# A change to a kernel

A Trainium2 kernel in Tile for eight cores. Each change is traced through the code before it is run; then its result is given, and at the end why.

## The inputs

From the reference program:

~~~python
D_MODEL = 2048
BATCH = 1
SEQ = 256
DEPTH = 1
MIX_WIDTH = D_MODEL
ATTN_WIDTH = MIX_WIDTH // 2
N_ATTN_HEADS = 8
HEAD_DIM = ATTN_WIDTH // N_ATTN_HEADS
ROT_DIM = HEAD_DIM // 4
ROPE_THETA = 500000.0
MOBA_BLOCK = 256
MOBA_TOPK = 3
Q_CHUNK = 32
REC_WIDTH = MIX_WIDTH - ATTN_WIDTH
N_REC_BLOCKS = 16
REC_BLOCK_DIM = REC_WIDTH // N_REC_BLOCKS
CONV_WIDTH = 4
RGLRU_C = 8.0
IN_COLS = 3 * ATTN_WIDTH + 2 * REC_WIDTH
D_FF = ((8 * D_MODEL // 3 + 127) // 128) * 128
FFN_HALF = 0.5
EPS = 1e-6
kernel_name = "macaron_moba_rglru_hybrid_layer"
_drawn_inputs = setup_float32
def setup_float32(seed: int = 0) -> dict:
    key = jax.random.key(0)
    ks = jax.random.split(key, 32)
    f32 = jnp.float32
    L = DEPTH
    def nrm(k, shape, scale):
        return jax.random.normal(k, shape, f32) * scale
    def gain(k, n):
        return 1.0 + 0.05 * jax.random.normal(k, (L, n), f32)
    a0 = jax.random.uniform(ks[13], (L, REC_WIDTH), f32, 0.9, 0.999)
    return {
        "x": nrm(ks[0], (BATCH, SEQ, D_MODEL), 1.0),
        "ffn1_pre_g": gain(ks[1], D_MODEL),
        "ffn1_w_gate_up": nrm(ks[2], (L, D_MODEL, 2 * D_FF), D_MODEL ** -0.5),
        "ffn1_w_down": nrm(ks[3], (L, D_FF, D_MODEL), D_FF ** -0.5),
        "ffn1_post_g": gain(ks[4], D_MODEL),
        "mix_pre_g": gain(ks[5], D_MODEL),
        "w_in": nrm(ks[6], (L, D_MODEL, IN_COLS), D_MODEL ** -0.5),
        "conv_w": nrm(ks[7], (L, CONV_WIDTH, REC_WIDTH), CONV_WIDTH ** -0.5),
        "conv_b": nrm(ks[8], (L, REC_WIDTH), 0.01),
        "rg_w_a": nrm(ks[9], (L, N_REC_BLOCKS, REC_BLOCK_DIM, REC_BLOCK_DIM), REC_BLOCK_DIM ** -0.5),
        "rg_b_a": nrm(ks[10], (L, REC_WIDTH), 0.01),
        "rg_w_x": nrm(ks[11], (L, N_REC_BLOCKS, REC_BLOCK_DIM, REC_BLOCK_DIM), REC_BLOCK_DIM ** -0.5),
        "rg_b_x": nrm(ks[12], (L, REC_WIDTH), 0.01),
        "rg_lambda": jnp.log(a0) - jnp.log1p(-a0),
        "attn_out_g": gain(ks[14], ATTN_WIDTH),
        "rec_out_g": gain(ks[15], REC_WIDTH),
        "w_out": nrm(ks[16], (L, MIX_WIDTH, D_MODEL), MIX_WIDTH ** -0.5),
        "mix_post_g": gain(ks[17], D_MODEL),
        "ffn2_pre_g": gain(ks[18], D_MODEL),
        "ffn2_w_gate_up": nrm(ks[19], (L, D_MODEL, 2 * D_FF), D_MODEL ** -0.5),
        "ffn2_w_down": nrm(ks[20], (L, D_FF, D_MODEL), D_FF ** -0.5),
        "ffn2_post_g": gain(ks[21], D_MODEL),
    }
def setup_float32(seed=0):
    import zlib
    import numpy as np
    out = dict(_drawn_inputs(seed))
    spreads = {}
    factors = {'conv_b': 3.109, 'rg_b_a': 42.243, 'rg_b_x': 26.089, 'ffn2_post_g': 3.493}
    for name, (base, spread) in spreads.items():
        noise = np.random.default_rng([zlib.crc32(name.encode()), seed]).standard_normal(out[name].shape)
        drawn = base * np.exp(spread * noise) if base else spread * noise
        out[name] = __import__('jax').numpy.asarray(drawn.astype(out[name].dtype))
    for name, factor in factors.items():
        out[name] = (out[name] * factor).astype(out[name].dtype)
    return out
def setup_inputs():
    return {k: jnp.asarray(v).astype(jnp.bfloat16) for k, v in setup_float32(0).items()}
~~~

## The kernel

This version passes the check below.

~~~python
import numpy as np
import ml_dtypes
from contextlib import ExitStack
import concourse.bass as bass
from concourse import mybir
C8 = ("core_a", "core_b", "hbm")
BF = mybir.dt.bfloat16
F32 = mybir.dt.float32
I32 = mybir.dt.int32
ACT = mybir.ActivationFunctionType
ALU = mybir.AluOpType
AX = mybir.AxisListType
ENG = mybir.EngineType
EPS = 1e-6
GROUPS = [list(range(8))]
def input_shard_spec():
    return {
        "ffn1_w_down": (None, C8, None),
        "ffn2_w_down": (None, C8, None),
        "w_out": (None, None, C8),
        "conv_w": (None, None, C8),
        "conv_b": (None, C8),
        "rg_w_a": (None, C8, None, None),
        "rg_b_a": (None, C8),
        "rg_w_x": (None, C8, None, None),
        "rg_b_x": (None, C8),
        "rg_lambda": (None, C8),
        "attn_out_g": (None, C8),
        "rec_out_g": (None, C8),
    }
def _consts():
    cb = np.zeros((128, 576), np.float32)
    cb[:, 0:128] = 1.0 / 2048
    q = np.arange(128)
    cb[:, 128:256] = np.where(q[None, :] > q[:, None], -1e30, 0.0)
    for m in range(16):
        cb[m + 16, 256 + m] = -1.0
        cb[m, 256 + 16 + m] = 1.0
    for p in range(128):
        cb[p, 288 + p % 16] = 1.0
        cb[p, 304 + 8 * (p % 16) + 7] = 1.0
    for c in range(8):
        cb[c, 440 + c:568:8] = 1.0
    cb[:, 570:572] = 1.0 / 1024
    cs = np.zeros((32, 512), np.float32)
    inv = 500000.0 ** (-np.arange(0, 32, 2, dtype=np.float32) / np.float32(32))
    ang = np.arange(256, dtype=np.float32)[None, :] * inv.astype(np.float32)[:, None]
    cs[:, 0:256] = np.concatenate([np.cos(ang), np.cos(ang)], 0)
    cs[:, 256:512] = np.concatenate([np.sin(ang), np.sin(ang)], 0)
    t = np.arange(128) // 8
    ct = ((t[:, None] == t[None, :]) / 2048.0).astype(np.float32)
    return cb.astype(ml_dtypes.bfloat16), cs, ct
def kernel(tc, ins, outs):
    nc = tc.nc
    V, S, T, G, Y = nc.vector, nc.scalar, nc.tensor, nc.gpsimd, nc.sync
    pid = nc.sync.partition_id()
    cb_np, cs_np, ct_np = _consts()
    cb_d = nc.inline_tensor(cb_np, name="cbf16")
    cs_d = nc.inline_tensor(cs_np, name="cossin")
    ct_d = nc.inline_tensor(ct_np, name="ctok")
    with ExitStack() as es:
        es.enter_context(tc.manual_schedule(engines={ENG.PE, ENG.Activation, ENG.DVE, ENG.Pool}))
        wp = es.enter_context(tc.sbuf_pool(name="wts", bufs=1))
        cp = es.enter_context(tc.sbuf_pool(name="cst", bufs=1))
        ap = es.enter_context(tc.sbuf_pool(name="act", bufs=1))
        sp = es.enter_context(tc.sbuf_pool(name="scr", bufs=2))
        pp = es.enter_context(tc.psum_pool(name="ps", bufs=1))
        ep = tc.alloc_tile_pool(name="early", bufs=1)
        def bank(tag, dt=F32):
            return pp.tile([128, 512 if dt == F32 else 1024], dt, tag=tag, bufs=3, name="bk" + tag)
        def sbank(dt=F32):
            return pp.tile([128, 512 if dt == F32 else 1024], dt, tag="s", bufs=2, name="sbk")
        dmas = []
        def wload(out, in_, depth=3):
            d = Y.dma_start(out, in_)
            if len(dmas) >= depth:
                tc.add_manual_dep(
                    d.ins, dmas[-depth].ins.name,
                    mybir.DependencyInfo(mybir.DependencyClass.Sync, mybir.DependencyReason.DATA),
                    reason="few loads in flight",
                )
            dmas.append(d)
            return d
        def lnexp_tables():
            S.add_instruction(mybir.InstLoadActFuncSet(name=nc.get_next_instruction_name(), ins=[], outs=[], act_func_set_id=6))
        vec = lambda n: ins[n].rearrange("o (k p) -> (o k) p", p=128)
        lnexp_tables()
        ident = cp.tile([128, 128], BF, name="ident")
        G.memset(ident[:], 0.0)
        G.affine_select(ident[:], ident[:], pattern=[[-1, 128]], compare_op=ALU.not_equal, fill=1.0, base=0, channel_multiplier=1)
        warm = ep.tile([128, 512], BF, name="warm")
        V.memset(warm[:], 0.0)
        epst = cp.tile([128, 1], F32, name="epst")
        V.memset(epst[:], EPS)
        dumt = cp.tile([128, 1], F32, name="dumt")
        onef = cp.tile([128, 128], F32, name="onef")
        V.memset(onef[:], 1.0)
        def touch(f):
            S.activation(dumt[:], epst[:], f)
        xt = [ep.tile([128, 2048], BF, tag="xt", bufs=2, name="xt") for h in range(2)]
        x0 = ins["x"][0]
        vg = cp.tile([16, 128], BF, name="vg1")
        Y.dma_start(xt[0][:, 0:1024], x0[0:128, 0:1024])
        Y.dma_start(vg[:], vec("ffn1_pre_g"))
        Y.dma_start(xt[0][:, 1024:2048], x0[0:128, 1024:2048])
        GU = {1: [], 2: []}
        def load_gu(n, k):
            W = ins[f"ffn{n}_w_gate_up"][0].rearrange("(k p) (t c) -> p k t c", p=128, t=2)
            wt = wp.tile([128, 1440], BF, tag="wgu", bufs=16, name="wgu")
            w = wt[:, 0:1376].rearrange("p (t c) -> p t c", t=2)
            if n == 1:
                wload(w, W[:, k, :, bass.ds(pid * 688, 688)])
            else:
                for t in range(2):
                    wload(w[:, t], W[:, k, t, bass.ds(pid * 688, 688)], 3)
            GU[n].append(wt)
        def tail_gu(n, k):
            w = GU[n][k]
            (V if n == 1 else G).tensor_copy(w[:, 1376:1440], w[:, 624:688])
        wd = [wp.tile([128, 5, 512], BF, name=f"wd{c}") for c in range(4)]
        wdt = wp.tile([64, 2048], BF, name="wdt")
        V.memset(wdt[0:16, :], 0.0)
        def load_d(n):
            W = ins[f"ffn{n}_w_down"][0]
            wload(wdt[16:64, :], W[640:688, :])
            for c in range(4):
                for j0, j1 in ((0, 3), (3, 5)):
                    wload(wd[c][:, j0:j1], W[128 * j0:128 * j1, 512 * c:512 * c + 512].rearrange("(j p) f -> p j f", p=128))
        xo = ep.tile([32, 2048], BF, name="xo")
        load_gu(1, 0)
        wload(xt[1][:], x0[128:256, :])
        for k in range(1, 16):
            load_gu(1, k)
        load_d(1)
        for h in range(2):
            Y.dma_start(xo[16 * h:16 * h + 16, :], x0[bass.ds(pid * 16 + 128 * h, 16), :])
        win = [wp.tile([128, 16, 128], BF, name=f"win{s}") for s in range(5)]
        WI = ins["w_in"][0].rearrange("(k p) (s c) -> p k s c", p=128, s=5)
        for s in (3, 0, 1, 4, 2):
            for b in range(4):
                wload(win[s][:, 4 * b:4 * b + 4], WI[:, 4 * b:4 * b + 4, s, bass.ds(pid * 128, 128)])
        wout = wp.tile([128, 16, 256], BF, name="wout")
        WO = ins["w_out"][0].rearrange("(k p) c -> p k c", p=128)
        for b in range(4):
            wload(wout[:, 4 * b:4 * b + 4], WO[:, 4 * b:4 * b + 4])
        cb = cp.tile([128, 576], BF, name="cb")
        cs = cp.tile([32, 512], F32, name="cs")
        ct = cp.tile([128, 128], F32, name="ct")
        par = cp.tile([128, 128], BF, name="par")
        G.memset(par[:], 0.0)
        wab = cp.tile([128, 2, 128], BF, name="wab")
        G.memset(wab[:], 0.0)
        for i, n in enumerate(["ffn1_post_g", "mix_pre_g", "mix_post_g", "ffn2_pre_g"]):
            G.dma_start(par[16 * i:16 * i + 16, :], vec(n))
        G.dma_start(par[80:84, :], ins["conv_w"][0])
        for i, n in enumerate(["conv_b", "rg_b_a", "rg_b_x", "rg_lambda", "attn_out_g", "rec_out_g"]):
            G.dma_start(par[84 + i:85 + i, :], ins[n][:, :])
        G.dma_start(cb[:], cb_d[:, :])
        for i, n in enumerate(["rg_w_a", "rg_w_x"]):
            for b in range(2):
                G.dma_start(wab[64 * b:64 * b + 64, i, 64 * b:64 * b + 64], ins[n][0, b])
        G.dma_start(cs[:], cs_d[:, :])
        G.dma_start(ct[:], ct_d[:, :])
        gf8 = cp.tile([8, 256], BF, name="gf8")
        G.dma_start(gf8[:], ins["ffn2_post_g"].rearrange("o (c f) -> (o c) f", c=8))
        ones = cb[:, 0:128]
        mask = cb[:, 128:256]
        rotm = cb[0:32, 256:288]
        sel = cb[:, 288:304]
        spread = lambda c: cb[:, 311 - c:439 - c]
        rep8 = cb[0:8, 440:568]
        onec = cb[:, 570:572]
        def two(shape, dt, name):
            return [ap.tile(shape, dt, name=f"{name}{h}") for h in range(2)]
        recv = [[ap.tile([128, 512], BF, name=f"rv{h}{c}") for c in range(4)] for h in range(2)]
        hAB = [[ap.tile([128, 8, 8, 16], BF, name=f"hAB{h}{i}") for i in range(2)] for h in range(2)]
        hsl = lambda h, k: hAB[h][k // 8][:, :, k % 8, :]
        mg = [two([128, 8, 130], BF, f"mg{i}") for i in range(2)]
        yr = two([128, 256], BF, "yr")
        fin = two([128, 8, 256], BF, "fin")
        shared = [t[:] for hh in recv for t in hh]
        shared += [t[:] for l in (*mg, yr, fin, *hAB) for t in l]
        cc = es.enter_context(tc.collective(replica_groups=GROUPS, shared_outs=shared, sems=40))
        nsem = [0]
        def xfer(out, in_, **kw):
            s = cc.sems[nsem[0]]
            nsem[0] += 1
            inc = cc.remote_dma_broadcast_einops(out, in_, remote_sem=s, **kw)
            cc.wait_inc(s, inc, acquire=[out])
        A2A = "R (S a) f -> S (R a) f"
        def dve_rsqrt(src, shape, tag):
            v, y, p = (sp.tile(shape, F32, tag=tag + x, name="rs" + x) for x in "vyp")
            V.tensor_scalar(v[:], src, EPS, None, ALU.add)
            V.tensor_scalar(y.bitcast(I32)[:], v.bitcast(I32)[:], -0.5, 1597463007.0, ALU.mult, ALU.add)
            V.tensor_tensor(p[:], y[:], y[:], ALU.mult)
            V.tensor_scalar(y[:], y[:], 0.375, None, ALU.mult)
            V.tensor_tensor(p[:], p[:], v[:], ALU.mult)
            V.scalar_tensor_tensor(p[:], p[:], -10.0 / 3.0, p[:], ALU.add, ALU.mult)
            V.scalar_tensor_tensor(y[:], p[:], 5.0, y[:], ALU.add, ALU.mult)
            return y
        def act_rsqrt(src, shape, tag, scale=1.0):
            l = sp.tile(shape, F32, tag=tag, name="lnt")
            S.activation(l[:], src, ACT.Ln, scale=scale, bias=epst[:])
            S.activation(l[:], l[:], ACT.Exp, scale=-0.5)
            return l
        wps = bank("g")
        for _ in range(7):
            T.matmul(wps[:], warm[:, 0:128], warm[:], start=True, stop=True)
        hT = [ep.tile([128, 16, 128], BF, name=f"hT1_{h}") for h in range(2)]
        g1 = cp.tile([128, 16], F32, name="g1")
        def x_in(h, q):
            tp = sbank(BF)
            for k in range(4):
                kk = 4 * q + k
                T.transpose(tp[:, 128 * k:128 * k + 128], xt[h][:, 128 * kk:128 * kk + 128], ident[:])
            V.tensor_tensor(
                hT[h][:, 4 * q:4 * q + 4, :], tp[:, 0:512].rearrange("p (k t) -> p k t", k=4),
                g1[:, 4 * q:4 * q + 4].unsqueeze(2).broadcast_to([128, 4, 128]), ALU.mult)
        vps = sbank(BF)
        T.transpose(vps[:, 0:16], vg[:], ident[0:16, 0:16])
        V.tensor_copy(g1[:], vps[:, 0:16])
        for q in range(4):
            x_in(0, q)
        def gu_mm(n, hs, k, banks):
            tails = GU[n]
            w, hsrc = tails[k][:, 0:1376].rearrange("p (t c) -> p t c", t=2), hs(k)
            st, en = k == 0, k == 15
            b0, b1, b2 = banks
            plan = []
            for t in range(2):
                for j in range(4):
                    o = 256 * t + 128 * (j % 2)
                    plan.append(((b0, b1)[j // 2][:, o:o + 128], w[:, t, 128 * j:128 * j + 128], t == 0 and j % 2 == 0))
            plan.append((b2[:, 0:128], w[:, 0, 512:640], True))
            plan.append((b2[:, 128:256], w[:, 1, 512:640], False))
            items = [(0.067, lambda o=o, lw=lw, f=f: T.matmul(o, lw, hsrc, start=st and f, stop=en, skip_group_check=True))
                     for o, lw, f in plan]
            for kk in ((k - 1,) if 0 < k < 15 else (14, 15) if k else ()):
                items.append((0.067, lambda kk=kk: T.matmul(b2[:, 256:384], tails[kk][:, 1312:1440], hs(kk), start=False, stop=en,
                                                            skip_group_check=True)))
            return items
        def ffn_evict(h, banks, rbc, tanh=False):
            b0, b1, b2 = banks
            hid = ap.tile([128, 6, 128], BF, tag=f"hid{h}", name="hid")
            def glu(g, u, out, parts, cols, mid=None):
                if rbc is not None:
                    gs = sp.tile([128, 256], F32, tag="gs", bufs=3, name="gs")
                    gs = gs[0:parts, 0:cols]
                    if cols == 256:
                        V.tensor_tensor(gs.rearrange("p (j t) -> p j t", j=2), g.rearrange("p (j t) -> p j t", j=2),
                                        rbc[0:parts].unsqueeze(1).broadcast_to([parts, 2, 128]), ALU.mult)
                    else:
                        V.tensor_tensor(gs, g, rbc[0:parts], ALU.mult)
                    g = gs
                if mid is None:
                    th = sp.tile([128, 256], F32, tag="th", bufs=3, name="th")
                    mid = th[0:parts, 0:cols]
                if tanh:
                    S.activation(mid, g, ACT.Tanh, scale=0.5)
                    yield
                    V.scalar_tensor_tensor(mid, mid, 1.0, g, ALU.add, ALU.mult)
                else:
                    S.activation(mid, g, ACT.Silu)
                    yield
                V.tensor_tensor(out, mid, u, ALU.mult)
                yield
            gl = [glu(bk[:, 0:256], bk[:, 256:512], hid[:, 2 * bi:2 * bi + 2, :].rearrange("p j t -> p (j t)"), 128, 256)
                  for bi, bk in ((0, b0), (1, b1))]
            gl.append(glu(b2[:, 0:128], b2[:, 128:256], hid[:, 4, :], 128, 128))
            gl.append(glu(b2[64:128, 256:384], b2[0:64, 256:384], hid[0:64, 5, :], 64, 128))
            next(gl[0])
            for i in range(4):
                if i < 3:
                    next(gl[i + 1])
                next(gl[i])
            return hid
        def down_items(h, hid, c, scale, tag="g"):
            st = {}
            sc = scale if scale is not None else 1.0
            two = c == 3
            cuts = ((0, 256), (256, 512)) if two else ((0, 512),)
            def mm(j):
                if j == 0:
                    st["bk"] = [bank(tag) for _ in cuts]
                for (c0, c1), bk in zip(cuts, st["bk"]):
                    w = wd[c][:, j, c0:c1] if j < 5 else wdt[:, 512 * c + c0:512 * c + c1]
                    hh = hid()[:, j, :] if j < 5 else hid()[0:64, 5, :]
                    T.matmul(bk[:, 0:c1 - c0], hh, w, start=j == 0, stop=j == 5)
            def evict():
                part = sp.tile([128, 512], BF, tag="part", bufs=4, name="part")
                bk = st["bk"]
                act = c % 2 == 1
                if not act or two:
                    V.tensor_scalar(part[:, 0:cuts[0][1]], bk[0][:, 0:cuts[0][1]], sc, None, ALU.mult)
                if act or two:
                    c0 = 256 if two else 0
                    S.activation(part[:, c0:512], bk[-1][:, 0:512 - c0], ACT.Copy, scale=sc)
                xfer(recv[h][c][:], part[:], rearrange=A2A)
            return [(0.28, lambda j=j: mm(j)) for j in range(6)] + [(0, evict)]
        def run(items):
            for _, f in items:
                f()
        queue, held = [], []
        def fill(us):
            while queue and us > 0:
                if queue[0][1] in held:
                    break
                c, f = queue.pop(0)
                f()
                us -= c
        def spin(us):
            bk = sbank()
            for _ in range(int(us / 0.06)):
                T.matmul(bk[:, 0:128], ident[:], ident[:], start=True, stop=True)
        bck = lambda t: t[:].unsqueeze(1).broadcast_to([128, 16, 16])
        bca = lambda col: col.unsqueeze(2).broadcast_to([128, 16, 16])
        def stats(sq, dve):
            ps = sbank()
            for k in range(16):
                T.matmul(ps[:, 0:16], ones, sq[:, 16 * k:16 * k + 16], start=k == 0, stop=k == 15)
            return dve_rsqrt(ps[:, 0:16], [128, 16], "st") if dve else act_rsqrt(ps[:, 0:16], [128, 16], "lnn")
        def norm_chain(fps, fview, gview, oview, gpre, xres, xnew, hout, dve=False):
            sq = sp.tile([128, 256], BF, tag="sq", bufs=3, name="sq")
            S.activation(sq[:], fps, ACT.Square)
            fg = sp.tile([128, 16, 16], F32, tag="fg", name="fg")
            V.tensor_tensor(oview(fg), fview, gview, ALU.mult)
            yield
            r = stats(sq, dve)
            V.tensor_tensor(fg[:], fg[:], bck(r), ALU.mult)
            V.tensor_tensor(xnew[:], fg[:], xres[:], ALU.add)
            sq2 = sp.tile([128, 256], BF, tag="sq", bufs=3, name="sq")
            S.activation(sq2[:], xnew[:].rearrange("p k a -> p (k a)"), ACT.Square)
            hg = sp.tile([128, 16, 16], F32, tag="hg", bufs=2, name="hg")
            V.tensor_tensor(hg[:], xnew[:], bca(gpre), ALU.mult)
            yield
            r2 = stats(sq2, dve)
            hm = sp.tile([128, 16, 16], BF, tag="hm", name="hm")
            for i in range(2):
                V.tensor_tensor(hm[:, 8 * i:8 * i + 8], hg[:, 8 * i:8 * i + 8], r2[:].unsqueeze(1).broadcast_to([128, 8, 16]), ALU.mult)
                xfer(hout[i][:], hm[:, 8 * i:8 * i + 8], repeat="R p k a -> S p R k a")
            yield
        def ffn1_norm(h):
            ps = sbank()
            for k in range(16):
                T.matmul(ps[:, 16 * k:16 * k + 16], recv[h][k // 4][:, 128 * (k % 4):128 * (k % 4) + 128], sel,
                         start=True, stop=True)
            yield from norm_chain(ps[:, 0:256], ps[:, 0:256].rearrange("p (k a) -> p k a", k=16), bca(gpost1[:]),
                                  lambda t: t[:], gmixpre, xres_[h], x1[h], hAB[h])
        def mix_norm(h):
            jr = lambda v: v.rearrange("p (r j) a -> p j r a", j=2)
            ps = sbank()
            for j in range(2):
                T.matmul(ps[:, 128 * j:128 * j + 128], yr[h][:, 128 * j:128 * j + 128], ident[:], start=True, stop=True)
            yield from norm_chain(ps[:, 0:256], ps[:, 0:256].rearrange("p (j r a) -> p j r a", j=2, r=8), jr(bca(gmixpost)),
                                  lambda t: jr(t[:]), g2pre, x1[h], x2[h], hAB[h], h == 1)
        rtok, rbc = [], []
        def x_stats(h):
            ssq = sp.tile([128, 2], F32, tag="ssq", name="ssq")
            for i in range(2):
                xs = xt[h][:, 1024 * i:1024 * i + 1024]
                if h == 1 and i == 1:
                    jv = ep.tile([128, 1024], F32, name="jv")
                    V.scalar_tensor_tensor(jv[:], xs, 1.0, xs, ALU.mult, ALU.mult, accum_out=ssq[:, i:i + 1])
                else:
                    junk = ep.tile([128, 1024], BF, tag="junk", name="junk")
                    S.activation(junk[:], xs, ACT.Square, accum_out=ssq[:, i:i + 1])
            l = sp.tile([128, 1], F32, tag="ssl", name="ssl")
            S.activation(l[:], ssq[:, 0:1], ACT.Identity, bias=ssq[:, 1:2])
            r = cp.tile([128, 1], F32, name=f"rtok{h}")
            S.activation(r[:], l[:], ACT.Ln, scale=1.0 / 2048, bias=epst[:])
            S.activation(r[:], r[:], ACT.Exp, scale=-0.5)
            if h == 1:
                for i in range(4):
                    xs = xt[1][:, 512 * i:512 * i + 512]
                    if i % 2 == 0:
                        V.tensor_scalar(xs, xs, r[:], None, ALU.mult)
                    else:
                        S.activation(xs, xs, ACT.Copy, scale=r[:])
                return
            dg = sp.tile([128, 128], F32, tag="dg", bufs=1, name="dg")
            S.activation(dg[:], ident[:], ACT.Copy, scale=r[:])
            rtok.append(r)
            yield
            ps = sbank()
            T.matmul(ps[:, 0:128], onef[:], dg[:], start=True, stop=True)
            rb = cp.tile([128, 128], F32, name=f"rbc{h}")
            V.tensor_copy(rb[:], ps[:, 0:128])
            rbc.append(rb)
            yield
        prm = cp.tile([128, 128], F32, name="prm")
        gpost1 = cp.tile([128, 16], F32, name="gpost1")
        spm = cp.tile([128, 4], F32, name="spm")
        m4 = cp.tile([128, 1], F32, name="m4")
        bh = cp.tile([128, 2], F32, name="bh")
        cdg = cp.tile([128, 4, 128], BF, name="cdg")
        gfin = cp.tile([128, 256], F32, name="gfin")
        xres_ = [cp.tile([128, 16, 16], F32, name=f"xres{h}") for h in range(2)]
        gmixpre, gmixpost, g2pre = prm[:, 16:32], prm[:, 32:48], prm[:, 48:64]
        cbias, gat, grc = prm[:, 84:85], prm[:, 88:89], prm[:, 89:90]
        def params():
            pps = sbank(BF)
            T.transpose(pps[:, 0:128], par[:], ident[:])
            V.tensor_copy(prm[:], pps[:, 0:128])
            lam = prm[:, 87:88]
            V.tensor_scalar(spm[:, 0:1], lam, -1.0, None, ALU.mult)
            V.tensor_tensor(spm[:, 1:2], spm[:, 0:1], lam, ALU.min)
            S.activation(spm[:, 1:2], spm[:, 1:2], ACT.Exp)
            S.activation(spm[:, 2:3], spm[:, 1:2], ACT.Ln, bias=1.0)
            touch(ACT.Silu)
            V.tensor_scalar(spm[:, 0:1], spm[:, 0:1], 0.0, None, ALU.max)
            V.tensor_scalar(gpost1[:], prm[:, 0:16], 0.5, None, ALU.mult)
            V.tensor_scalar(bh[:], prm[:, 85:87], 0.5, None, ALU.mult)
            for j in range(4):
                V.tensor_scalar(cdg[:, j, :], ident[:], prm[:, 80 + j:81 + j], None, ALU.mult)
            V.tensor_tensor(spm[:, 0:1], spm[:, 0:1], spm[:, 2:3], ALU.add)
            V.tensor_scalar(m4[:], spm[:, 0:1], -4.0, None, ALU.mult)
        gub = [[bank(t) for _ in range(3)] for t in "gb"]
        hid = [None, None]
        x1 = [cp.tile([128, 16, 16], F32, name=f"x1_{h}") for h in range(2)]
        x2 = [cp.tile([128, 16, 16], F32, name=f"x2_{h}") for h in range(2)]
        def own_x():
            xps = sbank(BF)
            for k in range(16):
                T.transpose(xps[:, 32 * k:32 * k + 32], xo[:, 128 * k:128 * k + 128], ident[0:32, 0:32])
            for h in range(2):
                V.tensor_copy(xres_[h][:], xps[:, 0:512].rearrange("p (k a) -> p k a", k=16)[:, :, 16 * h:16 * h + 16])
        xs0 = x_stats(0)
        next(xs0)
        for k in range(16):
            if k == 1:
                for _ in x_stats(1):
                    pass
            tail_gu(1, k)
            run(gu_mm(1, lambda k: hT[0][:, k, :], k, gub[0]))
            if k == 3:
                next(xs0)
            if 2 <= k < 6:
                x_in(1, k - 2)
            if k == 9:
                params()
            if k == 11:
                gps = sbank()
                T.matmul(gps[:, 0:256], rep8, gf8[:], start=True, stop=True)
                V.tensor_scalar(gfin[:], gps[:, 0:256], 0.5, None, ALU.mult)
            queue += gu_mm(1, lambda k: hT[1][:, k, :], k, gub[1])
            if 4 <= k < 15:
                fill(0.33 if k < 9 else 0.25)
            if k == 0:
                spin(0.9)
        hid[0] = ffn_evict(0, gub[0], rbc[0][:])
        def glu1():
            hid[1] = ffn_evict(1, gub[1], None, True)
        lnexp_tables()
        fill(1.0)
        for c in range(4):
            run(down_items(0, lambda: hid[0], c, rtok[0][:]))
            if c < 3:
                fill(0.1)
        queue.append((0, glu1))
        held.append(glu1)
        for c in range(4):
            queue += down_items(1, lambda: hid[1], c, 0.5, "b")
        n0 = ffn1_norm(0)
        own_x()
        fill(1.6)
        next(n0)
        fill(0.7)
        next(n0)
        fill(1.9)
        next(n0)
        fill(100)
        touch(ACT.Tanh)
        held.clear()
        fill(0.01)
        spin(1.2)
        for k in range(16):
            load_gu(2, k)
        n1 = ffn1_norm(1)
        xf = {}
        xz = ap.tile([128, 16, 136], BF, name="xz")
        G.memset(xz[:], 0.0)
        def own_pad(h):
            G.tensor_copy(xz[:].rearrange("p k (a c) -> p k a c", c=8)[:, :, 0:16, 7], x2[h][:])
        def own_tok(h):
            ps = sbank()
            for kk in range(2):
                for c in range(8):
                    T.matmul(ps[:, 128 * kk:128 * kk + 128], xz[:, 2 * c + kk, 7 - c:135 - c], ident[:],
                             start=c == 0, stop=c == 7)
            xf[h] = cp.tile([128, 256], F32, name=f"xf{h}")
            S.copy(xf[h][:], ps[:, 0:256])
        ep.release()
        mp = es.enter_context(tc.sbuf_pool(name="mix", bufs=2, reuse_waits="tile"))
        xrb = mp.tile([128, 260], BF, bufs=1, name="xrb")
        V.memset(xrb[:, 0:3], 0.0)
        hrec = mp.tile([128, 256], F32, bufs=1, name="hrec")
        qk, vt = [], []
        v3 = lambda o: o.rearrange("p (r a) -> p r a", r=8)
        def proj(h, s, out):
            for k in range(16):
                T.matmul(v3(out), win[s][:, k, :], hsl(h, k), start=k == 0, stop=k == 15)
        def mixer(h):
            t0 = 128 * h
            nk = 128 * (h + 1)
            sc = 128.0 ** -0.5
            msg = [ap.tile([128, 130], BF, name=f"msg{h}{i}") for i in range(2)]
            mt = lambda shape, dt, tag, bufs=2: mp.tile(shape, dt, tag=tag, bufs=bufs, name=tag)
            xcb, xc = mt([128, 128], BF, "xcb"), mt([128, 128], F32, "xc")
            qkb = mp.tile([128, 2, 128], BF, bufs=1, name=f"qk{h}")
            ro = mt([32, 2, 2, 128], F32, "ro")
            tr = mt([128, 2, 128], F32, "tr")
            tv, av = mt([128, 128], F32, "tv"), mt([128, 128], F32, "av")
            gr, gq = mt([128, 128], F32, "gr"), mt([128, 128], F32, "gq")
            w2, uv = mt([128, 128], F32, "w2"), mt([128, 128], F32, "uv")
            mx = mt([128, 4], F32, "mx")
            pf, pb, pT = mt([128, 256], F32, "pf"), mt([128, 256], BF, "pb"), mt([128, 256], BF, "pT")
            vT = mt([128, 128], BF, "vT")
            vb = mp.tile([128, 128], BF, bufs=1, name=f"v{h}")
            rc = mt([128, 128], F32, "rc")
            sqr, sqa = mt([128, 128], BF, "sqr"), mt([128, 128], BF, "sqa")
            qk.append(qkb)
            vt.append(vb)
            st = {}
            def p_xr():
                bx = bank("gb"[h])
                proj(h, 3, bx[:, 0:128])
                S.copy(xrb[:, 3 + t0:3 + t0 + 128], bx[:, 0:128])
            def p_q():
                st["qk"] = bank("gb"[h])
                proj(h, 0, st["qk"][:, 0:128])
            def conv():
                bc = bank("gb"[h])
                for j in range(4):
                    T.matmul(bc[:, 0:128], cdg[:, j, :], xrb[:, t0 + j:t0 + j + 128], start=j == 0, stop=j == 3)
                S.activation(xcb[:], bc[:, 0:128], ACT.Identity, bias=cbias)
                V.tensor_scalar(xc[:], bc[:, 0:128], cbias, None, ALU.add)
            def p_k():
                bqk = st["qk"]
                proj(h, 1, bqk[:, 128:256])
                S.copy(qkb[:].rearrange("p s t -> p (s t)"), bqk[:, 0:256])
                cos = cs[:, t0:t0 + 128].unsqueeze(1).broadcast_to([32, 2, 128])
                V.tensor_tensor(ro[:, 0], bqk[0:32, 0:256].rearrange("p (s t) -> p s t", s=2), cos, ALU.mult)
            def gates():
                bgt = bank("gb"[h])
                for i in range(2):
                    T.matmul(bgt[:, 128 * i:128 * i + 128], wab[:, i, :], xcb[:], start=True, stop=True)
                for i in range(2):
                    S.activation(tr[:, i, :], bgt[:, 128 * i:128 * i + 128], ACT.Tanh, scale=0.5, bias=bh[:, i:i + 1])
                S.activation(tv[:], tr[:, 0, :], ACT.Tanh, scale=m4[:], bias=m4[:])
            def decay():
                S.activation(av[:], tr[:, 0, :], ACT.Exp, scale=m4[:], bias=m4[:])
            def rope():
                brt = sbank()
                T.matmul(brt[0:32, 0:256], rotm, qkb[0:32].rearrange("p s t -> p (s t)"), start=True, stop=True)
                sin = cs[:, 256 + t0:256 + t0 + 128].unsqueeze(1).broadcast_to([32, 2, 128])
                V.tensor_tensor(ro[:, 1], brt[0:32, 0:256].rearrange("p (s t) -> p s t", s=2), sin, ALU.mult)
                V.tensor_tensor(qkb[0:32], ro[:, 0], ro[:, 1], ALU.add)
            def p_gr():
                bg = bank("gb"[h])
                proj(h, 4, bg[:, 0:128])
                S.copy(gr[:], bg[:, 0:128])
                G.tensor_tensor(gq[:], gr[:], gr[:], ALU.mult)
                G.tensor_scalar(gq[:], gq[:], 0.044715, 1.0, ALU.mult, ALU.add)
                G.tensor_tensor(gq[:], gq[:], gr[:], ALU.mult)
            def p_v():
                bv = bank("gb"[h])
                proj(h, 2, bv[:, 0:128])
                S.copy(vT[:], bv[:, 0:128])
            def v_tok():
                bvt = sbank(BF)
                T.transpose(bvt[:, 0:128], vT[:], ident[:])
                S.copy(vb[:], bvt[:, 0:128])
            def mult():
                V.scalar_tensor_tensor(w2[:], tv[:], -1.0, tv[:], ALU.add, ALU.mult)
                V.scalar_tensor_tensor(uv[:], tr[:, 1, :], 1.0, xc[:], ALU.add, ALU.mult)
                V.scalar_tensor_tensor(uv[:], tv[:], -0.5 * 0.375 * 2.0 ** 0.5, uv[:], ALU.mult, ALU.mult)
            def root():
                y, p = mt([128, 128], F32, "ry3"), mt([128, 128], F32, "rp3")
                V.tensor_scalar(y.bitcast(I32)[:], w2.bitcast(I32)[:], -0.5, 1597463007.0, ALU.mult, ALU.add)
                V.tensor_tensor(p[:], y[:], y[:], ALU.mult)
                V.tensor_tensor(uv[:], uv[:], y[:], ALU.mult)
                st["p"] = p
            def root2():
                p = st["p"]
                V.tensor_tensor(p[:], p[:], w2[:], ALU.mult)
                V.scalar_tensor_tensor(p[:], p[:], -10.0 / 3.0, p[:], ALU.add, ALU.mult)
                V.scalar_tensor_tensor(uv[:], p[:], 5.0, uv[:], ALU.add, ALU.mult)
            def scores():
                bs = bank("gb"[h])
                if h == 1:
                    T.matmul(bs[:, 0:128], qkb[:, 0, :], qk[0][:, 1, :], start=True, stop=True)
                T.matmul(bs[:, t0:t0 + 128], ident[:], mask, start=True, stop=False)
                T.matmul(bs[:, t0:t0 + 128], qkb[:, 0, :], qkb[:, 1, :], start=False, stop=True)
                V.tensor_reduce(mx[:, 0:1], bs[:, 0:nk], AX.X, ALU.max)
                V.tensor_scalar(mx[:, 1:2], mx[:, 0:1], -sc, None, ALU.mult)
                S.activation(pf[:, 0:nk], bs[:, 0:nk], ACT.Exp, scale=sc, bias=mx[:, 1:2], accum_out=mx[:, 2:3])
            def probs():
                V.reciprocal(mx[:, 3:4], mx[:, 2:3])
                V.tensor_scalar(pb[:, 0:nk], pf[:, 0:nk], mx[:, 3:4], None, ALU.mult)
            def probs_t():
                bt = bank("gb"[h], BF)
                for b in range(h + 1):
                    T.transpose(bt[:, 128 * b:128 * b + 128], pb[:, 128 * b:128 * b + 128], ident[:])
                S.copy(pT[:, 0:nk], bt[:, 0:nk])
            def gelu():
                S.activation(gq[:], gq[:], ACT.Tanh, scale=0.7978845608028654)
            def rec():
                V.tensor_tensor_scan(hrec[:, t0:t0 + 128], av[:], uv[:], 0.0 if h == 0 else hrec[:, t0 - 1:t0],
                                     ALU.mult, ALU.add)
                V.scalar_tensor_tensor(gq[:], gq[:], 1.0, gr[:], ALU.add, ALU.mult)
                V.scalar_tensor_tensor(rc[:], gq[:], 0.5, hrec[:, t0:t0 + 128], ALU.mult, ALU.mult)
                S.activation(sqr[:], rc[:], ACT.Square)
                V.tensor_scalar(msg[1][:, 0:128], rc[:], grc, None, ALU.mult)
            def attend():
                bo = bank("gb"[h])
                for b in range(h + 1):
                    T.matmul(bo[:, 0:128], vt[b][:], pT[:, 128 * b:128 * b + 128], start=b == 0, stop=b == h)
                S.activation(sqa[:], bo[:, 0:128], ACT.Square)
                V.tensor_scalar(msg[0][:, 0:128], bo[:, 0:128], gat, None, ALU.mult)
            def send(i):
                s2 = sbank()
                T.matmul(s2[:, 0:2], (sqa, sqr)[i][:], onec, start=True, stop=True)
                V.tensor_copy(msg[i][:, 128:130], s2[:, 0:2])
                xfer(mg[i][h][:], msg[i][:], repeat="R p f -> S p R f")
            def send_r():
                send(1)
            def send_a():
                send(0)
            return locals()
        def out_proj(h):
            bo = bank("gb"[h])
            tot = mp.tile([128, 2], F32, tag="tot", name="tot")
            for i in (1, 0):
                for r in range(8):
                    T.matmul(bo[:, 256 * i:256 * i + 256], mg[i][h][:, r, 0:128], wout[:, 8 * i + r, :],
                             start=r == 0, stop=r == 7)
                V.tensor_reduce(tot[:, i:i + 1], mg[i][h][:, :, 128:129].rearrange("p r s -> p s r"), AX.X, ALU.add)
            ry = dve_rsqrt(tot[:], [128, 2], "ry") if h else act_rsqrt(tot[:], [128, 2], "lny")
            ya = mp.tile([128, 256], F32, tag="ya", bufs=1, name="ya")
            S.activation(ya[:], bo[:, 0:256], ACT.Copy, scale=ry[:, 0:1])
            yb = mp.tile([128, 256], BF, tag="yb", name="yb")
            V.scalar_tensor_tensor(yb[:], bo[:, 256:512], ry[:, 1:2], ya[:], ALU.mult, ALU.add)
            xfer(yr[h][:], yb[:], rearrange=A2A)
        m0, m1 = mixer(0), mixer(1)
        do = lambda m, names: [m[n]() for n in names.split()]
        do(m0, "p_xr")
        fill(0.6)
        do(m0, "conv p_q gates mult p_k decay root")
        fill(0.6)
        do(m0, "rope root2 p_gr")
        fill(0.7)
        do(m0, "scores p_v gelu probs rec")
        fill(1.1)
        do(m0, "probs_t v_tok send_r attend")
        fill(0.5)
        do(m0, "send_a")
        lnexp_tables()
        fill(100)
        load_d(2)
        out_proj(0)
        n0 = mix_norm(0)
        next(n1)
        spin(0.6)
        next(n1)
        spin(1.1)
        next(n0)
        next(n1)
        spin(0.6)
        next(n0)
        spin(1.1)
        next(n0)
        touch(ACT.Tanh)
        do(m1, "p_xr")
        own_pad(0)
        hid2 = [None, None]
        fp = mp
        def finish(h):
            bf_ = bank("b")
            for c in range(8):
                T.matmul(bf_[:, 0:256], spread(c), recv[h][c // 2][:, 256 * (c % 2):256 * (c % 2) + 256],
                         start=c == 0, stop=c == 7)
            jk = fp.tile([128, 256], BF, tag="jk", name="jk")
            fs = fp.tile([128, 1], F32, tag="fs", name="fs")
            S.activation(jk[:], bf_[:, 0:256], ACT.Square, accum_out=fs[:])
            fg = fp.tile([128, 256], F32, tag="fgf", name="fgf")
            V.tensor_tensor(fg[:], bf_[:, 0:256], gfin[:], ALU.mult)
            yield
            bst = sbank()
            T.matmul(bst[:, 0:1], ct[:], fs[:], start=True, stop=True)
            rf = act_rsqrt(bst[:, 0:1], [128, 1], "lnf")
            ob = fp.tile([128, 256], BF, tag="ob", name="ob")
            V.scalar_tensor_tensor(ob[:], fg[:], rf[:], xf[h][:], ALU.mult, ALU.add)
            xfer(fin[h][:], ob[:], repeat="R p f -> S p R f")
            od = outs[0][0][128 * h:128 * h + 128].rearrange("(r a) (c f) -> (a c) r f", r=8, c=8)
            for i in range(2):
                (nc.sync, nc.scalar)[i if h else 0].dma_start(od[:, 4 * i:4 * i + 4], fin[h][:, 4 * i:4 * i + 4, :])
            yield
        def gate_up2(h):
            bks = [bank("gb"[h]) for _ in range(3)]
            items = []
            for k in range(16):
                if h == 0:
                    items.append((0, lambda k=k: tail_gu(2, k)))
                items += gu_mm(2, lambda k: hsl(h, k), k, bks)
            def glu():
                hid2[h] = ffn_evict(h, bks, None, h == 0)
            items.append((0, glu))
            for c in range(4):
                items += down_items(h, lambda: hid2[h], c, 0.5 if h == 0 else None)
            return items
        do(m1, "conv p_q gates mult p_k decay root")
        queue += gate_up2(0)
        fill(0.6)
        do(m1, "rope root2 p_gr")
        fill(0.7)
        do(m1, "scores p_v gelu probs rec")
        fill(1.3)
        do(m1, "probs_t v_tok send_r")
        fill(0.6)
        do(m1, "attend")
        fill(0.6)
        do(m1, "send_a")
        fill(2.4)
        out_proj(1)
        n1 = mix_norm(1)
        fill(2.4)
        next(n1)
        fill(0.7)
        next(n1)
        fill(2.0)
        next(n1)
        while hid2[0] is None:
            fill(0.01)
        touch(ACT.Silu)
        fill(100)
        own_tok(0)
        own_pad(1)
        f0 = finish(0)
        queue += gate_up2(1)
        while hid2[1] is None:
            fill(0.01)
        lnexp_tables()
        fill(2.0)
        next(f0)
        fill(0.8)
        next(f0)
        own_tok(1)
        fill(100)
        for _ in finish(1):
            pass
~~~

## The check

Each version is built for the chip and then run in the instruction-level simulator with its race detector on. The run must end, and the outputs must be finite and agree with the reference within bounds. A version can fail by a data race, a semaphore race, a deadlock, NaN or inf, wrong values, a read of memory that it has not written, or a refusal by the build. The simulator fills memory that was never written with NaN and refuses most reads of bytes that still belong to an earlier tile. Tile gives a tile its slot at its first write; tiles of one tag take their slots in the order in which the code first writes them, while other ready work may be reordered; a deadlock over slots is found when the kernel is built. The race detector takes semaphore waits and drains, with what follows from them, as order. Queue order serves between TensorE's matmuls and transposes, except in the row-tile case below; on another engine it does not order a compute instruction's write after an earlier compute instruction's read, whatever the distance. It also counts as data races, when nothing orders them, two engines on one PSUM bank and 32-partition quadrant, reads included; two matmuls from different row tiles of one tiling mode into one bank and quadrant; and two Pool instructions in which different Q7 cores both read or both write the same 16 partitions, the cores being counted from each operand's start partition. A wait on an engine's compute instruction covers its earlier compute instructions. Most reads of SBUF or PSUM bytes last written under another tensor's name are refused, padding included.

## Change 1, to the kernel above

~~~diff
--- before.py
+++ after.py
@@ -274,7 +274,7 @@
                     next(gl[i + 1])
                 next(gl[i])
             return hid
-        def down_items(h, hid, c, scale, tag="g"):
+        def down_items(h, hid, c, scale, tag="g", only=None):
             st = {}
             sc = scale if scale is not None else 1.0
             two = c == 3
@@ -289,7 +289,7 @@
             def evict():
                 part = sp.tile([128, 512], BF, tag="part", bufs=4, name="part")
                 bk = st["bk"]
-                act = c % 2 == 1
+                act = c % 2 == 1 if only is None else only
                 if not act or two:
                     V.tensor_scalar(part[:, 0:cuts[0][1]], bk[0][:, 0:cuts[0][1]], sc, None, ALU.mult)
                 if act or two:
@@ -459,7 +459,7 @@
         queue.append((0, glu1))
         held.append(glu1)
         for c in range(4):
-            queue += down_items(1, lambda: hid[1], c, 0.5, "b")
+            queue += down_items(1, lambda: hid[1], c, 0.5, "b", True)
         n0 = ffn1_norm(0)
         own_x()
         fill(1.6)
@@ -471,8 +471,8 @@
         fill(100)
         touch(ACT.Tanh)
         held.clear()
-        fill(0.01)
-        spin(1.2)
+        queue.pop(0)[1]()
+        spin(1.0)
         for k in range(16):
             load_gu(2, k)
         n1 = ffn1_norm(1)
@@ -662,7 +662,7 @@
         next(n1)
         spin(0.6)
         next(n1)
-        spin(1.1)
+        spin(1.6)
         next(n0)
         next(n1)
         spin(0.6)
@@ -690,10 +690,13 @@
             rf = act_rsqrt(bst[:, 0:1], [128, 1], "lnf")
             ob = fp.tile([128, 256], BF, tag="ob", name="ob")
             V.scalar_tensor_tensor(ob[:], fg[:], rf[:], xf[h][:], ALU.mult, ALU.add)
-            xfer(fin[h][:], ob[:], repeat="R p f -> S p R f")
+            for i in range(2):
+                q = slice(64 * i, 64 * i + 64)
+                xfer(fin[h][q], ob[q], repeat="R p f -> S p R f")
             od = outs[0][0][128 * h:128 * h + 128].rearrange("(r a) (c f) -> (a c) r f", r=8, c=8)
             for i in range(2):
-                (nc.sync, nc.scalar)[i if h else 0].dma_start(od[:, 4 * i:4 * i + 4], fin[h][:, 4 * i:4 * i + 4, :])
+                q = slice(64 * i, 64 * i + 64)
+                (nc.sync, nc.scalar)[i if h else 0].dma_start(od[q], fin[h][q])
             yield
         def gate_up2(h):
             bks = [bank("gb"[h]) for _ in range(3)]
@@ -727,7 +730,8 @@
         next(n1)
         fill(0.7)
         next(n1)
-        fill(2.0)
+        while hid2[0] is None:
+            fill(0.01)
         next(n1)
         while hid2[0] is None:
             fill(0.01)
@@ -735,16 +739,20 @@
         fill(100)
         own_tok(0)
         own_pad(1)
+        queue += gate_up2(1)
+        fill(1.0)
+        lnexp_tables()
         f0 = finish(0)
-        queue += gate_up2(1)
+        fill(0.5)
+        next(f0)
+        fill(0.8)
+        next(f0)
+        touch(ACT.Silu)
+        fill(0.5)
+        own_tok(1)
         while hid2[1] is None:
             fill(0.01)
         lnexp_tables()
-        fill(2.0)
-        next(f0)
-        fill(0.8)
-        next(f0)
-        own_tok(1)
         fill(100)
         for _ in finish(1):
             pass
~~~

### Trace

1. The hunks in order.
 - `down_items` gains `only=None`; the signature alone changes.
 - `act = c % 2 == 1 if only is None else only`: chooses the engine that reads the PSUM banks into `part`.
 - FFN1 half 1 passes `True`: four evictions from tag "b" banks.
 - `fill(0.01); spin(1.2)` becomes `queue.pop(0)[1](); spin(1.0)`: one queue entry, tag "s" bank.
 - `spin(1.1)` becomes `spin(1.6)`: tag "s" bank.
 - `finish`: one `xfer` of `fin[h]` becomes two on partitions 0:64 and 64:128; the output DMAs are split by partition, not by r. One more semaphore per half.
 - `fill(2.0)` becomes a loop until `hid2[0]` is set, before the last `next(n1)`.
 - The tail: `gate_up2(1)` is queued and partly run before both `next(f0)`; a table load and a `touch(ACT.Silu)` are added, and `own_tok(1)` moves. Tags "b" and "s", and "g" for the down projections.

2. `only`. The conditional expression parses as `(c % 2 == 1) if only is None else only`. With `True`, c = 0, 1, 2 have `two` False and `cuts = ((0, 512),)`: VectorE is skipped, ScalarE copies `part[:, 0:512]` from `bk[-1][:, 0:512]`. For c = 3, VectorE writes `part[:, 0:256]` from the first bank and ScalarE `part[:, 256:512]` from the second. All 512 columns are written in each case before `xfer`, and the two engines read different banks. `sc` is 0.5, an immediate. Nothing is left unwritten.

3. Does `queue.pop(0)` take the intended entry? `queue.append((0, glu1))` follows the leftover FFN1 half 1 matmuls. `fill(100)` runs entries until `if queue[0][1] in held: break`, and `held` contains only `glu1`. The leftover cost is below 176 × 0.067 = 11.8, far under 100, so entry 0 is `glu1`. The pop sets `hid[1]`; formerly one down matmul went with it, now that stays queued for the mixer's `fill(0.6)`. `hid()` is read lazily, after `glu1`. Closed.

4. The spins. `int(1.0 / 0.06)` is 16 and `int(1.6 / 0.06)` is 26 matmuls into columns 0:128 of one "s" bank, with start and stop each time. Nobody reads them, and the tile is released after the last. These are delays on TensorE only.

5. Semaphores in `finish`. `sems=40`, one per `xfer`. Down projections: 2 FFNs × 2 halves × 4 = 16. `norm_chain`: 4 chains × 2 = 8. `send`: 4. `out_proj`: 2. `finish`: now 2 × 2 = 4. The sum is 34, highest index 33, so the list is not exceeded, and each transfer has its own semaphore.

6. Shapes in `finish`. `ob[q]` is [64, 256], `fin[h][q]` is [64, 8, 256], which matches "R p f -> S p R f" with p = 64. `od` is [128, 8, 256]: a steps 2048 elements and c steps 256, eight c making one a, so (a c) merges at step 256 and `od[q]` is [64, 8, 256]. Partitions come from dim 0 in each. The two q cover 0:128, and each output DMA reads exactly the half that one `acquire=[out]` names. How the library treats a partition slice of a shared tile is not printed; no suspicion rests on it.

7. The loop before the last `next(n1)`. It runs the rest of `gate_up2(0)` up to and including its `glu`, and one down matmul. Those use "g" banks, `hsl(0, k)` and `hid2[0]`. The last stage of `mix_norm(1)` multiplies `hg` by `r2` and sends to `hAB[1]`, whose earlier readers are mixer 1's `proj` matmuls, already issued. `r2` comes from `stats(sq2, dve)`, which belongs to that same third stage, so its "s" tile is not held across the loop. Fine.

8. Table sets in the tail. `gate_up2(1)` has 10 entries at k = 0, 11 at k = 1 to 14 and 12 at k = 15: 176 entries of 0.067, about 11.8. The fills before the final loop give 1.0 + 0.5 + 0.8 + 0.5 = 2.8, so the Silu `glu` runs in `while hid2[1] is None`, after `touch(ACT.Silu)`. The Ln and Exp of `finish(0)` follow `lnexp_tables()`. The order suits the sets.

9. Banks in the tail. "g" has 3, "b" has 3, "s" has 2, together the 8 banks of PSUM, so "b" cannot have more than three live tiles. `gate_up2(1)` runs `bks = [bank("gb"[h]) for _ in range(3)]` with h = 1: three "b" tiles. `fill(1.0)` then executes 15 entries (14 × 0.067 = 0.938 leaves credit, 15 ends it). The first ten are k = 0: four go to b0, four to b1, two to b2. So all three tiles have had their first write, and all three "b" slots are taken.

10. `finish(0)` is a generator; its body starts at `next(f0)`. By then `fill(0.5)` has run 8 more entries, 23 in all: k = 0, k = 1, and two of k = 2. The body begins `bf_ = bank("b")`, a line the diff leaves alone, and its first write is `T.matmul(bf_[:, 0:256], spread(c), ...)`. That is a fourth "b" tile. Which slot can it get? The earlier "b" tiles of mixer 1 and `out_proj(1)` are already behind the three of `gate_up2(1)`. One of b0, b1, b2 must be released.

11. When is b0 released? Its remaining accesses are the matmuls for k = 2 to 15 and the reads in `ffn_evict(1, bks, None, False)`. All are queued entries that run in later `fill` calls; the evictions run in `while hid2[1] is None`, after both `next(f0)`. b1 and b2 are in the same state.

12. Could the remaining gate/up matmuls overtake the `spread` matmul? They do not depend on `bf_`. But `tc.manual_schedule(engines={ENG.PE, ...})` names TensorE, so its order is the written order, and the Trainium skill's page on TensorE says that matmuls start and complete in program order, only weight loads being pulled ahead. The `spread` matmul waits for a slot whose release needs matmuls standing behind it on the same queue. That is a cycle.

13. Was it closed before? In the earlier order, `while hid2[1] is None: fill(0.01)` came ahead of `next(f0)`, so the `glu` reads of all three "b" tiles were already written, and `bf_` waited only on earlier instructions. The moved loop removed exactly that wait. The down projections of half 1 use the default "g" tag, so they add no "b" tile and free none.

14. Remaining moves, briefly. `own_tok(1)` reads `xz` after `own_pad(1)` wrote it on Pool, and uses an "s" bank; `xf[1]` is written before `finish(1)` reads it. `finish(1)` comes after `fill(100)`, with the "b" tiles evicted. No further trouble there.

15. Weighing. The only fault found is the fourth "b" tile in `finish(0)` while three half-accumulated ones hold the slots. It does not depend on timing: under the written TensorE order it occurs on every schedule, and the slot allocation meets it at build time, before any simulation. The forecast is a deadlock over slots.

Verdict before the run: it deadlocks (chance of passing: 4 in 100).

### Result

The version deadlocked.

~~~text
concourse.bass_interp.DeadlockException: Deadlock detected!
Tile bkb_2114 (needed by I-2115, InstMatmult from kernel.py::680) is waiting for a slot of tag 'b' of pool 'ps' (bufs=3); all of that tag's slots are held by bkb_2087, bkb_2088, bkb_2089.
If the tiles on a line above must be live at the same time, raise bufs= for their tag or give some of them another tag.
Core 0, ins I-2116, InstMatmult from kernel.py::680 deadlocked waiting for instruction I-2115, InstMatmult from kernel.py::680 to start in instruction I-2116
Core 0, ins I-2117, InstMatmult from kernel.py::680 deadlocked waiting for instruction I-2116, InstMatmult from kernel.py::680 to start in instruction I-2117
Core 0, ins I-2125, InstActivation from kernel.py::684 deadlocked waiting for instruction I-2122, InstMatmult from kernel.py::680 to complete in instruction I-2125
Core 0, ins I-2127, InstTensorTensor from kernel.py::686 deadlocked waiting for instruction I-2125, InstActivation from kernel.py::684 to complete in instruction I-2127
Core 0, ins I-2128, InstMatmult from kernel.py::236 deadlocked waiting for instruction I-2122, InstMatmult from
~~~

## Trying a fix

Steps 9 to 12 found this: `bkb_2114`, first written by I-2115 at line 680, is `bf_`; `bkb_2087` to `bkb_2089` are the three `bks`. I-2128 at line 236 waits behind it; the message is cut there. `bf_` needs another tag; "g" is idle then.

~~~diff
--- before.py
+++ after.py
@@ -676,5 +676,5 @@
         fp = mp
         def finish(h):
-            bf_ = bank("b")
+            bf_ = bank("g")
             for c in range(8):
                 T.matmul(bf_[:, 0:256], spread(c), recv[h][c // 2][:, 256 * (c % 2):256 * (c % 2) + 256],
~~~

At the first `next(f0)`, `fill(100)` has written every eviction of half 0's "g" banks, and half 1's down projections open theirs later, so `bf_` finds a slot. Both its reads precede the first `yield`, so it holds nothing up. For `finish(1)`, the last `fill(100)` has evicted "g" too. PSUM stays at eight banks. What remains is the never simulated partition-split transfer of `fin` and the added table loads; both traced clean, so the risk is small. Chance of passing: 86 in 100.

The patched version passed the check.

The run confirms that `bf_` on tag "g" removes the cycle and that no second fault shows in the check; the patched version was not run on a chip. The patch cures the fault and gives up no hunk of the change, so `finish(0)` stays ahead of the loop on `hid2[1]`. Another place to mend is `bf_ = sbank()`, untested here. The added table loads and the split transfers passed only together with the rest.

## Why change 1 failed

The deciding rule is that a tile takes its slot at its first write, and that a tag has only `bufs` slots, three for "b". It comes from the check's description and the `bank` helper. A slot is not freed by work that stands behind its claimant on an engine that `tc.manual_schedule` keeps in written order.

Before the change, `while hid2[1] is None: fill(0.01)` stood ahead of `next(f0)` and protected the `bank("b")` line.

On a chip. The build stops while the instructions are being ordered, so no program exists and nothing reaches a chip.

The trace in hindsight. The forecast was right. Steps 9 to 13 decided it, and they hold: three "b" tiles written by entry 10 of the 15 that `fill(1.0)` runs, a fourth asked for after entry 23, and the releases standing behind it.

Step 6 left open how the library treats `fin[h][q]`. The patched version keeps the two 64-partition transfers and passes, which settles that for the checker. The same pass agrees with the 34 semaphores of step 5 and the popped `glu1` of step 3. The trace named no second fault, and the run showed none.

To carry over. When a consumer is moved ahead of a loop that finishes work on a PSUM tag, count the tiles of that tag already written and unreleased against `bufs`. Then check whether their last accesses, or any work those accesses wait for, stand behind the newcomer's first write on an engine kept in written order.
